# A change to a kernel

A Trainium2 kernel in Tile. Each change is traced through the code before it is run; then its result is given, and at the end why.

## The inputs

From the reference program:

~~~python
D_MODEL = 1024
BATCH = 1
SEQ = 256
DEPTH = 2
ATTN_HEADS = 16
HEAD_DIM = 64
ATTN_WIDTH = ATTN_HEADS * HEAD_DIM
IDX_HEADS = 8
IDX_DIM = 64
IDX_SCALE = (IDX_HEADS ** -0.5) * (IDX_DIM ** -0.5)
TOPK_MAX = 256
Q_BLOCK = 128
ROPE_THETA = 10000.0
D_INNER = 2 * D_MODEL
SSM_HEAD_DIM = 64
SSM_HEADS = D_INNER // SSM_HEAD_DIM
SSM_GROUPS = 4
HEADS_PER_GROUP = SSM_HEADS // SSM_GROUPS
D_STATE = 128
SSM_CONV = 4
SSM_CHUNK = 256
XBC_WIDTH = D_INNER + 2 * SSM_GROUPS * D_STATE
D_FF = 2816
FFN_CONV = 3
EPS = 1e-6
SPLITS = (ATTN_WIDTH, ATTN_WIDTH, ATTN_WIDTH, IDX_HEADS * IDX_DIM, IDX_DIM, IDX_HEADS,
          D_INNER, XBC_WIDTH, SSM_HEADS, D_MODEL, D_MODEL)
IN_WIDTH = sum(SPLITS)
SPLIT_POINTS = tuple(int(v) for v in np.cumsum(SPLITS)[:-1])
DEPTH_2 = 1
N_HEADS = D_MODEL // HEAD_DIM
N_MOBA = N_HEADS // 4
N_FOX = (N_HEADS - N_MOBA) // 2
N_DIL = N_HEADS - N_MOBA - N_FOX
N_ALIBI = N_MOBA + N_DIL
MOBA_BLOCK = 256
MOBA_TOPK = 3
MOBA_QCHUNK = 32
def setup_inputs(seed=0):
    out = dict(first_inputs(seed))
    for name, value in second_inputs(seed + 1).items():
        if name != "x":
            out[name + "_2"] = value
    return out
def setup_inputs(seed=0):
    import zlib
    import numpy as np
    out = dict(_drawn_inputs(seed))
    spreads = {}
    factors = {'q_norm_g': 7.449,
     'k_norm_g': 7.283,
     'ssm_conv_b': 8.0,
     'd_skip': 3.242,
     'ffn_conv_b': 8.0,
     'attn_norm_2': 2.978,
     'q_gain_2': 6.313,
     'k_gain_2': 6.254,
     'out_gain_2': 4.468,
     'mlp_norm_2': 3.542}
    for name, (base, spread) in spreads.items():
        noise = np.random.default_rng([zlib.crc32(name.encode()), seed]).standard_normal(out[name].shape)
        drawn = base * np.exp(spread * noise) if base else spread * noise
        out[name] = __import__('jax').numpy.asarray(drawn.astype(out[name].dtype))
    for name, factor in factors.items():
        out[name] = (out[name] * factor).astype(out[name].dtype)
    return out
~~~

## The kernel

This version passes the check below. Parts that the changes do not touch are left out, as marked.

~~~python
from contextlib import ExitStack
import numpy as np
import concourse.bass as bass
import concourse.tile as tile
from concourse import mybir
from concourse._compat import with_exitstack
F32 = mybir.dt.float32
F32R = mybir.dt.float32r
I32 = mybir.dt.int32
AF = mybir.ActivationFunctionType
OP = mybir.AluOpType
AX = mybir.AxisListType
P = 128
T = 256
TS = T + 2
D = 1024
KD = 8
HEADS = 16
HD = 64
IDX_HEADS = 8
IDX_SCALE = (8 ** -0.5) * (64 ** -0.5)
N_KEEP = 64
# ... lines 23 to 30 stand in the diff
N_DIL = 6
N_MOBA = 4
# ... lines 33 to 40 left out
PCW = _o
@with_exitstack
def block_stack(ctx: ExitStack, tc: tile.TileContext, A, out, dbg=None):
    nc = tc.nc
    pool = ctx.enter_context(tc.tile_pool(name="sb", bufs=1))
    psum = ctx.enter_context(tc.tile_pool(name="ps", bufs=1, space=bass.MemoryType.PSUM))
    def sb(shape, tag, dtype=F32, bufs=1):
        return pool.tile(list(shape), dtype, tag=tag, name=tag, bufs=bufs)
    def ps_mm():
        return psum.tile([P, 512], F32, tag="mm", name="mm", bufs=4)
    wide = {"on": False, "n": 0}
    def ps_acc():
        wide["n"] += 1
        return ps_sd() if wide["on"] and wide["n"] % 2 else ps_mm()
    def ps_sd():
        return psum.tile([P, 512], F32, tag="sd", name="sd", bufs=4)
    V, S, G, TE = nc.vector, nc.scalar, nc.gpsimd, nc.tensor
    def show(name, ap):
        if dbg is not None and name in dbg:
            nc.gpsimd.dma_start(dbg[name], ap)
# ... lines 61 to 67 stand in the diff
    ones = kc[:, 256:384]
    inv_freq = kc[:, 640:672]
    onehot = kc[0:64, 672:704]
    par = [sb([P, PCW], f"par{l}") for l in range(2)]
    par2 = sb([P, 24], "par2")
    rows = sb([P, 390], "rows")
    onehotr = sb([64, 32], "onehotr", F32R)
# ... lines 75 to 90 left out
        S.activation(a, a, AF.Exp, scale=-1.0)
        V.tensor_scalar(z, a, 2.0, None, op0=OP.add)
        V.reciprocal(z, z)
        V.tensor_tensor(z, a, z, op=OP.mult)
        V.tensor_tensor(a, z, z, op=OP.mult)
# ... lines 96 to 98 left out
        V.scalar_tensor_tensor(q, q, 1.0, z, op0=OP.add, op1=OP.mult)
# ... lines 100 to 120 left out
        V.tensor_scalar(half, ang, 0.5, None, op0=OP.mult)
        V.tensor_tensor(x2, half, half, op=OP.mult)
# ... lines 123 to 130 left out
        V.scalar_tensor_tensor(ps_, ps_, 1.0, half, op0=OP.add, op1=OP.mult)
# ... lines 132 to 136 left out
        V.scalar_tensor_tensor(sin, pc_, 1.0, ps_, op0=OP.add, op1=OP.mult)
        V.tensor_scalar(sin, sin, 2.0, None, op0=OP.mult)
        V.tensor_tensor(cos, ps_, ps_, op=OP.mult)
# ... lines 140 to 142 left out
        trig.update(cos=cos, sin=sin)
    def rope_tables(g, scale, tag):
# ... lines 145 to 147 left out
        for t in range(2):
# ... lines 149 to 153 left out
            else:
                V.scalar_tensor_tensor(ct[:, t, 0:32], cos[:, t], scale, g[:, 0:32], op0=OP.mult, op1=OP.mult)
                V.scalar_tensor_tensor(ct[:, t, 32:64], cos[:, t], scale, g[:, 32:64], op0=OP.mult, op1=OP.mult)
                V.scalar_tensor_tensor(st[:, t, 0:32], sin[:, t], -scale, g[:, 32:64], op0=OP.mult, op1=OP.mult)
# ... lines 158 to 181 stand in the diff
    def cm(ws, n_tiles, kt_n, xh, xl, evac):
# ... lines 183 to 210 stand in the diff
                    k = hf * 4 + j
                    w = slice(j * width, (j + 1) * width)
                    TE.matmul(acc[:, t], xh(k)[:, tk], wh[:, w], start=k == 0 and t == 0, stop=False)
                    TE.matmul(acc[:, t], xl(k)[:, tk], wh[:, w], start=False, stop=False)
                    TE.matmul(acc[:, t], xh(k)[:, tk], wl[:, w], start=False, stop=k == 7 and t == 1)
            if hf == 1:
                evac(acc)
# ... lines 218 to 250 stand in the diff
        dense = list(dense)
        n = sum(d[1] for d in dense)
        done = at = 0
        for g, _ in dense:
            for _ in g:
                done += 1
                while at < len(side) and at * n < done * len(side):
                    side[at]()
                    at += 1
                background()
        while at < len(side):
            side[at]()
            at += 1
    def some(g, n):
        for _ in range(n):
            next(g)
            background()
    def run(g, items=()):
        items, n = list(items), 0
        for _ in g:
            n += 1
            background()
            while items and items[0][0] <= n:
                items.pop(0)[1]()
        for i in items:
            i[1]()
    ada_work = []
    tick = {"n": 0.0, "per": 1.0}
    def pace(per):
        tick.update(n=0.0, per=per)
    later = []
    def defer(steps, f):
        later.append([steps, f])
    def background():
# ... lines 285 to 289 left out
        if ada_work and tick["n"] >= tick["per"]:
            tick["n"] -= tick["per"]
            ada_work.pop(0)()
    mods = [sb([P, 48], f"mod{l}") for l in range(2)]
    gains = [sb([P, 16], f"gain{l}") for l in range(2)]
    def pcol(l, name):
        a, b = PC[name]
        return par[l][:, a:b]
    def ada_steps(l, tags=None):
# ... lines 299 to 311 stand in the diff
                    V.scalar_tensor_tensor(gain[:, i:i + 1], mod[:, 8 + i:9 + i], 1.0, pcol(l, "norm1_g")[:, i:i + 1],
                                           op0=OP.add, op1=OP.mult)
                    return
                s = slice(2 * i, 2 * i + 2)
                V.tensor_tensor(mod[:, s], mod[:, s], par[l][:, s], op=OP.add)
                if 16 <= i < 20:
                    c = 2 * i - 32
                    V.scalar_tensor_tensor(gain[:, 8 + c:10 + c], mod[:, s], 1.0, pcol(l, "norm2_g")[:, c:c + 2],
# ... lines 320 to 322 left out
    class Norm:
        def __init__(self, n, inv_n, keep=False, then=None, lag=1):
            self.n, self.inv_n, self.seen, self.keep, self.then, self.lag = n, inv_n, 0, keep, then, lag
        def add(self, x):
            self.seen += 1
            sq = sb([P, T], "nacc" if self.seen == 1 else "t1k", bufs=2 if self.seen == 1 else 9)
# ... lines 329 to 351 stand in the diff
        def spread(self):
            pb = ps_sd()
            for t in range(2):
                TE.matmul(pb[:, t * P:(t + 1) * P], bc(self.tok[:, t:t + 1], [P, P]), ident, start=True, stop=True)
            self.rows = pb[:, 0:T]
            if self.keep:
                self.rows = sb([P, T], "nrows")
                S.copy(self.rows, pb[:, 0:T])
# ... lines 360 to 366 stand in the diff
            self.l = sb([P, KD, T], "H1", F32R)
        def add(self, k, rows, gain, shift):
            a = sb([P, T], "t1k", bufs=9)
            V.scalar_tensor_tensor(a, xT[:, k], gain[:, k:k + 1], rows, op0=OP.mult, op1=OP.mult)
            if shift is None:
                split_act(a, self.h[:, k], self.l[:, k])
                return
            S.activation(self.h[:, k], a, AF.Identity, bias=shift[:, k:k + 1])
            V.scalar_tensor_tensor(self.l[:, k], a, shift[:, k:k + 1], self.h[:, k].bitcast(F32),
                                   op0=OP.add, op1=OP.subtract)
        def all(self, rows, gain, shift):
            for k in range(KD):
                self.add(k, rows, gain, shift)
        def parts(self):
# ... lines 381 to 385 left out
        def add(self, k, gain, shift):
            h, l = self.h[:, k], self.l[:, k]
            S.activation(h[:, 0:T], xT[:, k], AF.Copy, scale=gain[:, k:k + 1])
            V.scalar_tensor_tensor(l[:, 0:T], xT[:, k], gain[:, k:k + 1], h[:, 0:T].bitcast(F32),
                                   op0=OP.mult, op1=OP.subtract)
            if shift is not None:
                c = bc(shift[:, k:k + 1], [P, 2])
                V.tensor_copy(h[:, T:TS], c)
                V.tensor_tensor(l[:, T:TS], c, h[:, T:TS].bitcast(F32), op=OP.subtract)
    def behind(norm, shifted, ev, n):
        def f(acc):
            u = sb([P, T], "t1k", bufs=9)
            V.tensor_tensor(u, acc[:, 0:T], norm.rows, op=OP.mult)
            if shifted:
                b = sb([P, 1], "sft", bufs=4)
                V.tensor_copy(b, acc[:, T:T + 1])
                S.activation(u, u, AF.Identity, bias=b)
            ev(n, u)
        return f
    def transpose_heads(src, dst, n_pairs):
        def f():
            pt = ps_sd()
            for j in range(n_pairs):
                for t in range(2):
                    TE.transpose(pt[:, j * T + t * P: j * T + (t + 1) * P], src[:, t, j * P:(j + 1) * P], ident)
            for j in range(n_pairs):
                S.copy(dst(j), pt[:, j * T:(j + 1) * T])
        defer(4, f)
    def rope(acc, nh, ct, st, res):
        a4 = acc.rearrange("p t (h d) -> p t h d", d=HD)
        w = nh * HD
        t1 = res.rearrange("p t (h d) -> p t h d", d=HD)
        t2 = sb([P, 2, 256], "rp2", bufs=2)[:, :, 0:w].rearrange("p t (h d) -> p t h d", d=HD)
        def tab(x, lo, hi):
            return bc(x[:, :, lo:hi].unsqueeze(2), [P, 2, nh, hi - lo])
        V.tensor_tensor(t1, a4, tab(ct, 0, 64), op=OP.mult)
        V.tensor_tensor(t2[:, :, :, 0:32], a4[:, :, :, 32:64], tab(st, 0, 32), op=OP.mult)
# ... lines 423 to 437 stand in the diff
            V.tensor_tensor(y.rearrange("p (t h) -> p t h", t=2), y.rearrange("p (t h) -> p t h", t=2),
                            bc(tok.unsqueeze(2), [P, 2, nh]), op=OP.mult)
        return y
    def by_head(dst, src, r, nh):
        V.tensor_tensor(dst.rearrange("p t (h d) -> p t h d", d=HD),
                        src.rearrange("p t (h d) -> p t h d", d=HD),
                        bc(r.rearrange("p (t h) -> p t h", t=2).unsqueeze(3), [P, 2, nh, HD]), op=OP.mult)
    def softmax_steps(p, qt, kt, v, logits, o_evac):
        st = {}
        def scores():
            pr = sb([P, 2, 384], "P0", bufs=2)
            nm = sb([P, 4], "nm", bufs=3)
# ... lines 450 to 497 left out
    def first_layer(l, norm, scaled):
        ws = Stream(A[f"w{l}"])
        mod, gain = mods[l], gains[l]
        rw = rows[:, l * 192:(l + 1) * 192]
        g1h = sb([P, 8], "g1h")
        nd = Normed()
        hh, hl = nd.parts()
        oa = None
        def ev_ga(n, acc):
            nonlocal oa
            if oa is None:
                oa = sb([P, KD, T], "O")
# ... lines 510 to 521 stand in the diff
        else:
            g = first(ws, [("c", P, TS)] * 4, *scaled.parts(),
                      [behind(norm, True, ev_ga, n) for n in range(4)])
            some(g, 4)
            nd.all(norm.rows, gain[:, 0:8], mod[:, 0:8])
            run(g)
        wide["on"] = False
        cwh = sb([P, 24, 4], "cwh")
        cbh = sb([P, 24], "cbh")
# ... lines 531 to 535 left out
        qk = [sb([P, T], f"Q{i}") for i in range(16)]
# ... lines 537 to 543 left out
        def ev_iq(i):
            def f(acc):
                r = sb([P, 2, 256], "rp1", bufs=3)
                rope(acc, 4, ic, is_, r)
# ... lines 548 to 553 stand in the diff
            transpose_heads(r, lambda p: ikt, 1)
            V.tensor_scalar(iw, acc[:, :, 64:72], IDX_SCALE, None, op0=OP.mult)
            V.tensor_tensor(dtu, acc[:, :, 72:104], bc(rw[:, 0:32].unsqueeze(1), [P, 2, 32]), op=OP.add)
        qr = [None] * 4
        def ev_q(i):
            def f(acc):
                qr[i] = head_rstd(acc, 4)
                x = sb([P, 2, 256], "rp1", bufs=3)
                rope(acc, 4, qc, qs_, x)
                transpose_heads(x, lambda p: qk[2 * i + p], 2)
            return f
        def ev_k(i):
            def f(acc):
                r = head_rstd(acc, 4)
                x = sb([P, 2, 256], "rp1", bufs=3)
                rope(acc, 4, kc_, ks_, x)
                by_head(x, x, r, 4)
                transpose_heads(x, lambda p: qk[8 + 2 * i + p], 2)
            return f
        def ev_v(i):
# ... lines 574 to 586 stand in the diff
                r = slice(h % 2 * HD, (h % 2 + 1) * HD)
                sc = ps_sd()
                TE.matmul(sc[:, 0:P], iqt[r, h // 2, 0:P], ikt[r, 0:P], start=True, stop=True)
                TE.matmul(sc[:, P:384], iqt[r, h // 2, P:T], ikt[r, 0:T], start=True, stop=True)
                rl = sb([P, 384], "rp2", bufs=2)
                S.activation(rl, sc[:, 0:384], AF.Relu)
                for t in range(2):
                    o, w = SPAN[t]
                    prev = cneg[:, T - w:T] if h == 0 else work[t]
# ... lines 596 to 612 stand in the diff
            ath[p] = sb([P, T], f"Q{p}", F32R)
            atl[p] = sb([P, T], f"Q{8 + p}", F32R)
            split_act(po, ath[p], atl[p])
        def logits(p, t, j, sc, dst, nm, sm):
            o, w = SPAN[t]
            h4 = 2 * p % 4 + j
# ... lines 619 to 626 stand in the diff
            ch = n + 16 if n < 8 else n - 8
            dst = bcm[:, n] if n < 8 else xs[ch // 8][:, ch % 8]
            c = sb([P, T], "t1k", bufs=9)
            S.activation(c, acc, AF.Identity, scale=cwh[:, ch, 3:4], bias=cbh[:, ch:ch + 1])
# ... lines 631 to 633 left out
            th = sb([P, T], "t1k", bufs=9)
# ... lines 635 to 637 left out
            th = sb([P, T], "t1k", bufs=9)
# ... lines 639 to 642 left out
        weave([(group(i), 6) for i in range(1, 4)] + [(cm(ws, 24, 8, hh, hl, ev_xbc), 24)], side)
# ... lines 644 to 648 left out
        core = {}
        def steps_dt():
# ... lines 651 to 654 left out
            ae = sb([P, 32], "ae")
            S.activation(ae, rw[:, 32:64], AF.Exp)
            a2 = sb([P, 2, 2, 32], "a2")
# ... lines 658 to 663 stand in the diff
            csf = sb([64, T], "csf")
            S.copy(csf, pc[0:64, 0:T])
# ... lines 666 to 677 stand in the diff
                TE.matmul(pcb[:, 0:T], bcm[:, g, 0:P], bcm[:, 4 + g], start=True, stop=True)
                TE.matmul(pcb[:, T:384], bcm[:, g, P:T], bcm[:, 4 + g, P:T], start=True, stop=True)
# ... lines 680 to 683 left out
                for t in range(2):
                    px = ps_sd()
# ... lines 686 to 688 left out
                    V.tensor_tensor(xd[:, t].rearrange("p (h d) -> p h d", d=HD),
                                    px.rearrange("p (h d) -> p h d", d=HD),
                                    bc(core["dt"][:, t, 8 * g:8 * g + 8].unsqueeze(2), [P, 8, HD]), op=OP.mult)
                core.update(cb=cb, xd=xd)
            return f
        def pair(c):
            w = {}
            def weights():
                pd = ps_sd()
# ... lines 698 to 705 stand in the diff
                V.tensor_tensor(e, e, bc(core["cb"].unsqueeze(1), [P, 2, 384]), op=OP.mult)
                w["w"], w["xd"] = e, core["xd"]
            def product():
                py = ps_sd()
                for j in range(2):
                    h = 2 * c + j
                    r = slice(j * HD, (j + 1) * HD)
                    hc = slice((h % 8) * HD, (h % 8 + 1) * HD)
# ... lines 714 to 718 left out
        def group_items(g):
            a, b = zip(*[pair(c) for c in range(4 * g, 4 * g + 4)])
            return [group_start(g), a[0], a[1], b[0], a[2], b[1], a[3], b[2], b[3]]
        def group_end(g):
            def then(rows):
                if g % 2 == 0:
                    yl.append(sb([P, KD, T], ("B2", "B3")[g // 2], F32R))
                for c in range(4 * g, 4 * g + 4):
                    x = xs[c // 8][:, c % 8]
                    V.scalar_tensor_tensor(x, x, gs[:, c:c + 1], rows, op0=OP.mult, op1=OP.mult)
# ... lines 729 to 735 stand in the diff
        gs = sb([P, 16], "gs")
        V.tensor_scalar(gs, pcol(l, "ssm_g"), 0.5, None, op0=OP.mult)
        tg = {}
        def ev_gate(n, acc):
            th = sb([P, T], "tg", bufs=3)
            S.activation(th, acc, AF.Tanh, scale=0.5)
# ... lines 742 to 755 stand in the diff
            show("oa", oa[:, 0]), show("y0", xs[0][:, 0]), show("dt", core["dt"]), show("ncs", core["ncs"])
        mh = sb([P, KD, T], "S0", F32R)
        ml = sb([P, KD, T], "S1", F32R)
        def ev_os(i):
            def f(n, acc):
                k = 2 * i + n
                b = sb([P, T], "t1k", bufs=9)
                V.scalar_tensor_tensor(b, tg[n], 1.0, acc, op0=OP.add, op1=OP.mult)
# ... lines 764 to 780 stand in the diff
        if l == 0:
            show("x_mid", xT)
        nd = Normed()
        hh, hl = nd.parts()
        fwh = sb([P, 22, 3], "fwh")
        fbh = sb([P, 22], "fbh")
# ... lines 787 to 791 left out
        def ev_up(n, acc):
# ... lines 793 to 795 left out
            c = sb([P, T], "t1k", bufs=9)
# ... lines 797 to 803 left out
            th = sb([P, T], "t1k", bufs=9)
# ... lines 805 to 807 left out
            split_act(th, ph[i], pl[i])
        pace(1e9)
        g = first(ws, [("c", P, TS)] * 4, *sc.parts(), [behind(norm, True, ev_up, n) for n in range(4)])
        some(g, 4)
        nd.all(norm.rows, gain[:, 8:16], mod[:, 24:32])
        ph = hi_tiles(22, ("M",))
# ... lines 814 to 820 stand in the diff
            norm2.add(xT[:, n])
            if l == 0:
# ... lines 823 to 829 stand in the diff
    def second_layer(norm, sc):
        tabs = sb([P, 3, T], "cact")
        nc.sync.dma_start(tabs, A["tables"])
        dist, dist_dil, mult_dil = tabs[:, 0], tabs[:, 1], tabs[:, 2]
        ws = Stream(A["w2"])
        nd = Normed()
        hh, hl = nd.parts()
        qk = [sb([P, T], f"Q{i}") for i in range(16)]
# ... lines 838 to 843 left out
            def f(acc):
                r = head_rstd(acc, 4, late and late.tok)
                x = sb([P, 2, 256], "rp1", bufs=3)
                V.tensor_tensor(x, acc, bc(gains[:, which, i * 256:(i + 1) * 256].unsqueeze(1), [P, 2, 256]),
                                op=OP.mult)
                by_head(x, x, r, 4)
                transpose_heads(x, lambda p: qk[8 * which + 2 * i + p], 2)
            return f
        def ev_v(i, late=None):
            def f(acc):
                dst = v[:, :, i * 256:(i + 1) * 256]
                if late is None:
                    S.copy(dst, acc)
                    return
                for t in range(2):
                    S.activation(dst[:, t], acc[:, t], AF.Copy, scale=late.tok[:, t:t + 1])
            return f
        g = first(ws, [("t", 256)] * 3, *sc.parts(), [ev_qk(0, 0, norm), ev_qk(0, 1, norm), ev_v(0, norm)])
        some(g, 8)
        nd.all(norm.rows, par2[:, 0:8], None)
        run(g)
        gf = sb([P, 3, T], "O")
        def ev_g(n, acc):
# ... lines 867 to 874 stand in the diff
                w = slice(6 * k, 6 * k + 6)
                TE.matmul(acc, wh[:, w], hh(k), start=k == 0, stop=False)
                TE.matmul(acc, wh[:, w], hl(k), start=False, stop=False)
                TE.matmul(acc, wl[:, w], hh(k), start=False, stop=k == 7)
            ft = sb([6, T], "t1k", bufs=9)
            S.copy(ft, acc)
            gate["ft"] = ft
        def forget_log():
# ... lines 883 to 894 left out
        def forget_sums():
# ... lines 896 to 899 left out
            cum = sb([32, T], "csf")
            S.copy(cum, pc[0:32, 0:T])
            gate["cum"] = cum
        def forget_tables():
# ... lines 904 to 915 left out
        def o_evac(p, po):
            S.copy(y[:, p], po)
        def logits(p):
            def f(p, t, j, sc, dst, nm, sm):
# ... lines 920 to 936 left out
                else:
                    S.activation(dst, dst, AF.Exp, bias=nm)
                    V.scalar_tensor_tensor(dst, dst, 1.0, mult_dil[:, lo:T], op0=OP.mult, op1=OP.mult,
                                           accum_out=sm)
# ... lines 941 to 945 left out
        yl = [None] * KD
        def group_norm(a, b):
            def then(rows):
                for k in range(a, b):
                    V.scalar_tensor_tensor(y[:, k], y[:, k], og[:, k:k + 1], rows, op0=OP.mult, op1=OP.mult)
                    if a == 2:
                        V.scalar_tensor_tensor(y[:, k], gf[:, k - 2], 1.0, y[:, k], op0=OP.add, op1=OP.mult)
                    yh[k] = sb([P, T], f"Q{k}", F32R)
# ... lines 954 to 960 stand in the diff
        def group_steps():
            for i, evs in ((1, (0, 1)), (2, (0, 1)), (1, (2,)), (3, (0, 1)), (2, (2,)), (3, (2,))):
                for e in evs:
# ... lines 964 to 977 stand in the diff
            norm.add(xT[:, n])
            sc.add(n, par2[:, 16:24], None)
        wide["on"] = True
        run(first(ws, [("c", P, T)] * 4, lambda k: yh[k], lambda k: yl[k],
                  [lambda acc, n=n: ev_out(n, acc[:, 0:T]) for n in range(4)]))
        run(cm(ws, 4, 8, lambda k: yh[k], lambda k: yl[k], lambda n, acc: ev_out(n + 4, acc)))
        show("x2", xT)
        nd = Normed()
        hh, hl = nd.parts()
        ph = pl = None
        def ev_up(n, acc):
            r = sb([P, T], "t1k", bufs=9)
# ... lines 990 to 994 left out
        nd.all(norm.rows, par2[:, 16:24], None)
        ph = hi_tiles(32, ("S0", "S1"))
        pl = lo_tiles(32, ("B2", "B3", "M", "O"))
        run(g)
        run(cm(ws, 28, 8, hh, hl, lambda n, acc: ev_up(n + 4, acc)))
        def ev_down(n, acc):
            V.tensor_tensor(xT[:, n], acc, xT[:, n], op=OP.add)
# ... lines 1002 to 1010 stand in the diff
def _cm(w, tiles=None):
    k, n = w.shape
    b = w.reshape(k // P, P, n // P, P).transpose(1, 2, 0, 3)
    if tiles is not None:
        b = b[:, tiles]
    return b.reshape(P, -1)
def _first(ws):
    return _tm(np.concatenate(ws, axis=1))
def _tm(w):
    return w.reshape(KD, P, -1).transpose(1, 0, 2).reshape(P, -1)
def _cols(v):
    return v.reshape(-1, P).T
# ... lines 1023 to 1033 stand in the diff
    up = i["w_up"][l]
    parts += [_first([i["w_out"][l][:, 128 * n:128 * n + 128] for n in range(4)]), _cm(i["w_out"][l], [4, 5, 6, 7]), _first([up[:, 128 * n:128 * n + 128] for n in (0, 22, 1, 23)]),
              _cm(up, [t for n in range(2, 22) for t in (n, 22 + n)]), _cm(i["w_down"][l])]
    return np.concatenate(parts, axis=1)
def _pack_second(i):
    w = i["w_in_2"][0]
    parts = [_first([w[:, c:c + 256] for c in (0, 1024, 2048)]), _tm(w[:, 3072:3078])]
    parts += [_tm(w[:, 1024 * c + 256 * j:1024 * c + 256 * j + 256])
# ... lines 1042 to 1045 left out
    return np.concatenate(parts, axis=1)
# ... lines 1047 to 1065 left out
def _layout(i):
# ... lines 1067 to 1072 left out
    rows = []
# ... lines 1074 to 1103 left out
~~~

## The check

Each version is built for the chip and then run in the instruction-level simulator with its race detector on. The run must end, and the outputs must be finite and agree with the reference within bounds. A version can fail by a data race, a semaphore race, a deadlock, NaN or inf, wrong values, a read of memory that it has not written, or a refusal by the build. The simulator fills memory that was never written with NaN and refuses most reads of bytes that still belong to an earlier tile. Tile gives a tile its slot at its first write; tiles of one tag take their slots in the order in which the code first writes them, while other ready work may be reordered; a deadlock over slots is found when the kernel is built.

## Change 1, to the kernel above

~~~diff
--- before.py
+++ after.py
@@ -23,8 +23,9 @@
 SSM_HEADS = 32
 D_FF = 2816
 EPS = 1e-6
-RAW = 3
+RAW = 5
 WB = 4
+WL = 5
 NEG = -1e30
 TAKEN = -3e38
 SPAN = ((0, P), (P, T))
@@ -61,7 +62,6 @@
     def bc(ap, shape):
         return ap.broadcast_to(list(shape))
     kc = sb([P, 704], "kc")
-    nc.sync.dma_start(kc, A["consts"])
     ident = kc[:, 0:128]
     tri_ones = kc[:, 128:384]
     cneg = kc[:, 384:640]
@@ -158,24 +158,22 @@
                 V.scalar_tensor_tensor(st[:, t, 32:64], sin[:, t], scale, g[:, 0:32], op0=OP.mult, op1=OP.mult)
         return ct, st
     cact = sb([P, 1024], "cact")
-    ctmp = sb([P, 2, 1024], "raw", bufs=RAW)[:, 0]
+    ctmp = sb([P, 1024], "raw", bufs=RAW)
     nc.sync.dma_start(cact, A["c"].partition_broadcast(P))
     S.activation(ctmp, cact, AF.Tanh, scale=0.5)
     V.scalar_tensor_tensor(cact, ctmp, 1.0, cact, op0=OP.add, op1=OP.mult)
     class Stream:
         def __init__(self, ap):
             self.ap, self.at = ap, 0
-        def load(self, n):
-            raw = sb([P, 2048], "raw", bufs=RAW)
-            nc.sync.dma_start(raw[:, 0:n], self.ap[:, self.at:self.at + n])
+        def split(self, n):
+            raw = sb([P, 1024], "raw", bufs=RAW)[:, 0:n]
+            nc.sync.dma_start(raw, self.ap[:, self.at:self.at + n])
             self.at += n
-            return raw
-    def split(raw, n):
-        wh = sb([P, 1024], "wh", F32R, WB)
-        wl = sb([P, 1024], "wl", F32R, WB)
-        S.copy(wh[:, 0:n], raw)
-        V.tensor_tensor(wl[:, 0:n], raw, wh[:, 0:n].bitcast(F32), op=OP.subtract)
-        return wh, wl
+            wh = sb([P, 1024], "wh", F32R, WB)[:, 0:n]
+            wl = sb([P, 1024], "wl", F32R, WL)[:, 0:n]
+            S.copy(wh, raw)
+            V.tensor_tensor(wl, raw, wh.bitcast(F32), op=OP.subtract)
+            return wh, wl
     def split_act(src, hi, lo):
         S.copy(hi, src)
         V.tensor_tensor(lo, src, hi.bitcast(F32), op=OP.subtract)
@@ -183,28 +181,24 @@
         total, at = n_tiles * kt_n, 0
         acc = None
         while at < total:
-            nb = min(16, total - at)
-            raw = ws.load(nb * 128)
-            for h0 in range(0, nb, 8):
-                hb = min(8, nb - h0)
-                wh, wl = split(raw[:, h0 * 128:(h0 + hb) * 128], hb * 128)
-                for b in range(hb):
-                    n, k = divmod(at, kt_n)
-                    if k == 0:
-                        acc = ps_acc()[:, 0:T]
-                    w = slice(b * 128, b * 128 + 128)
-                    TE.matmul(acc, wh[:, w], xh(k), start=k == 0, stop=False)
-                    TE.matmul(acc, wh[:, w], xl(k), start=False, stop=False)
-                    TE.matmul(acc, wl[:, w], xh(k), start=False, stop=k == kt_n - 1)
-                    if k == kt_n - 1:
-                        evac(n, acc)
-                    at += 1
-                yield
+            nb = min(8, total - at)
+            wh, wl = ws.split(nb * 128)
+            for b in range(nb):
+                n, k = divmod(at, kt_n)
+                if k == 0:
+                    acc = ps_acc()[:, 0:T]
+                w = slice(b * 128, b * 128 + 128)
+                TE.matmul(acc, wh[:, w], xh(k), start=k == 0, stop=False)
+                TE.matmul(acc, wh[:, w], xl(k), start=False, stop=False)
+                TE.matmul(acc, wl[:, w], xh(k), start=False, stop=k == kt_n - 1)
+                if k == kt_n - 1:
+                    evac(n, acc)
+                at += 1
+            yield
     def tm(ws, width, xh, xl, evac):
-        raw = ws.load(8 * width)
         acc = ps_mm()[:, 0:2 * width].rearrange("p (t n) -> p t n", t=2)
         for hf in range(2):
-            wh, wl = split(raw[:, hf * 4 * width:(hf + 1) * 4 * width], 4 * width)
+            wh, wl = ws.split(4 * width)
             for t in range(2):
                 tk = slice(t * P, t * P + P)
                 for j in range(4):
@@ -218,33 +212,28 @@
             yield
     def first(ws, items, xh, xl, evacs):
         total = sum(i[1] for i in items)
-        per = min(KD, 2048 // total)
-        part = max(1, 1024 // total)
+        per = min(KD, max(1, 1024 // total))
         acc = [ps_acc() for _ in items]
         for k0 in range(0, KD, per):
-            raw = ws.load(per * total)
-            for k1 in range(0, per, part):
-                m = min(part, per - k1)
-                wh, wl = split(raw[:, k1 * total:(k1 + m) * total], m * total)
-                for j in range(m):
-                    k = k0 + k1 + j
-                    o = j * total
-                    for a, it in zip(acc, items):
-                        w = slice(o, o + it[1])
-                        o += it[1]
-                        if it[0] == "c":
-                            c = slice(0, it[2])
-                            TE.matmul(a[0:it[1], c], wh[:, w], xh(k)[:, c], start=k == 0, stop=False)
-                            TE.matmul(a[0:it[1], c], wh[:, w], xl(k)[:, c], start=False, stop=False)
-                            TE.matmul(a[0:it[1], c], wl[:, w], xh(k)[:, c], start=False, stop=k == KD - 1)
-                            continue
-                        for t in range(2):
-                            tk = slice(t * P, t * P + P)
-                            b = a[:, t * it[1]:(t + 1) * it[1]]
-                            TE.matmul(b, xh(k)[:, tk], wh[:, w], start=k == 0 and t == 0, stop=False)
-                            TE.matmul(b, xl(k)[:, tk], wh[:, w], start=False, stop=False)
-                            TE.matmul(b, xh(k)[:, tk], wl[:, w], start=False, stop=k == KD - 1 and t == 1)
-                yield
+            wh, wl = ws.split(per * total)
+            for k in range(k0, k0 + per):
+                o = (k - k0) * total
+                for a, it in zip(acc, items):
+                    w = slice(o, o + it[1])
+                    o += it[1]
+                    if it[0] == "c":
+                        c = slice(0, it[2])
+                        TE.matmul(a[0:it[1], c], wh[:, w], xh(k)[:, c], start=k == 0, stop=False)
+                        TE.matmul(a[0:it[1], c], wh[:, w], xl(k)[:, c], start=False, stop=False)
+                        TE.matmul(a[0:it[1], c], wl[:, w], xh(k)[:, c], start=False, stop=k == KD - 1)
+                        continue
+                    for t in range(2):
+                        tk = slice(t * P, t * P + P)
+                        b = a[:, t * it[1]:(t + 1) * it[1]]
+                        TE.matmul(b, xh(k)[:, tk], wh[:, w], start=k == 0 and t == 0, stop=False)
+                        TE.matmul(b, xl(k)[:, tk], wh[:, w], start=False, stop=False)
+                        TE.matmul(b, xh(k)[:, tk], wl[:, w], start=False, stop=k == KD - 1 and t == 1)
+            yield
         for a, it, ev in zip(acc, items, evacs):
             ev(a[0:it[1]] if it[0] == "c" else a[:, 0:2 * it[1]].rearrange("p (t n) -> p t n", t=2))
     def weave(dense, side):
@@ -299,13 +288,18 @@
         ws = Stream(A[f"ada{l}"])
         mod, gain = mods[l], gains[l]
         def step(i):
-            def f():
-                raw = sb([P, 2, 1024], tags[i], bufs=1) if tags else sb([P, 2, 1024], "raw", bufs=RAW)
-                nc.sync.dma_start(raw.rearrange("p a b -> p (a b)"), ws.ap[:, i * 2048:(i + 1) * 2048])
+            def f(between=None):
+                if tags:
+                    raw = sb([P, 2, 1024], tags[i])
+                    nc.sync.dma_start(raw.rearrange("p a b -> p (a b)"), ws.ap[:, i * 2048:(i + 1) * 2048])
                 for j in range(2):
                     n = i + 8 * j if i < 8 else 2 * i + j
-                    V.scalar_tensor_tensor(raw[:, j], raw[:, j], 0.5, cact, op0=OP.mult, op1=OP.mult,
-                                           accum_out=mod[:, n:n + 1])
+                    w = raw[:, j] if tags else sb([P, 1024], "raw", bufs=RAW)
+                    if not tags:
+                        nc.sync.dma_start(w, ws.ap[:, (2 * i + j) * 1024:(2 * i + j + 1) * 1024])
+                    V.scalar_tensor_tensor(w, w, 0.5, cact, op0=OP.mult, op1=OP.mult, accum_out=mod[:, n:n + 1])
+                if between:
+                    between()
                 if i < 8:
                     m, b_ = [x.rearrange("p (a b) -> p a b", b=8)[:, :, i] for x in (mod[:, 0:16], par[l][:, 0:16])]
                     V.tensor_tensor(m, m, b_, op=OP.add)
@@ -329,23 +323,22 @@
             S.activation(sq, x, AF.Square)
             if self.seen == 1:
                 self.acc = sq
-            elif self.seen < self.n:
+            else:
                 G.tensor_tensor(self.acc, self.acc, sq, op=OP.add)
-            if self.seen < self.n:
-                return
-            self.last = sq
-            if self.then is None:
-                self.sums()
-                self.spread()
-                return
-            defer(self.lag, self.sums)
-            defer(self.lag + 1, self.spread)
+            if self.seen == self.n:
+                defer(self.lag, self.sums)
+                defer(self.lag + 1, self.spread)
+        def all(self, x):
+            sq = sb([P, KD, T], "H1")
+            S.activation(sq, x, AF.Square)
+            self.acc = sb([P, T], "nacc", bufs=2)
+            V.tensor_reduce(self.acc, sq.rearrange("p k t -> p t k"), AX.X, OP.add)
+            self.sums()
+            self.spread()
         def sums(self):
             ss = ps_sd()
-            for i, a in enumerate((self.acc, self.last)):
-                for t in range(2):
-                    TE.matmul(ss[:, t:t + 1], a[:, t * P:(t + 1) * P], ones[:, 0:1],
-                              start=i == 0 and t == 0, stop=i == 1 and t == 1)
+            for t in range(2):
+                TE.matmul(ss[:, t:t + 1], self.acc[:, t * P:(t + 1) * P], ones[:, 0:1], start=t == 0, stop=t == 1)
             v = sb([P, 2], "nv", bufs=2)
             V.tensor_scalar(v, ss[:, 0:2], self.inv_n, EPS, op0=OP.mult, op1=OP.add)
             self.tok = rsqrt(v, 2)
@@ -360,7 +353,6 @@
             if self.then is not None:
                 self.then(self.rows)
     xT = sb([P, KD, T], "X")
-    nc.scalar.dma_start(xT, A["xT"])
     class Normed:
         def __init__(self):
             self.h = sb([P, KD, T], "H0", F32R)
@@ -423,15 +415,13 @@
         V.tensor_tensor(t2[:, :, :, 32:64], a4[:, :, :, 0:32], tab(st, 32, 64), op=OP.mult)
         G.tensor_tensor(t1, t1, t2, op=OP.add)
     def head_rstd(acc, nh, tok=None):
-        w = nh * HD
-        sq = sb([P, 2, 256], "rp2", bufs=2)[:, :, 0:w]
-        if tok is None:
-            S.activation(sq, acc, AF.Square)
-        else:
-            for t in range(2):
-                S.activation(sq[:, t], acc[:, t], AF.Square, scale=tok[:, t:t + 1])
+        sq = sb([P, 2, 256], "rp2", bufs=2)
         v = sb([P, 2 * nh], "hv", bufs=2)
-        V.tensor_reduce(v, sq.rearrange("p t (h d) -> p (t h) d", d=HD), AX.X, OP.add)
+        for t in range(2):
+            for h in range(nh):
+                c = slice(h * HD, (h + 1) * HD)
+                S.activation(sq[:, t, c], acc[:, t, c], AF.Square, scale=1.0 if tok is None else tok[:, t:t + 1],
+                             accum_out=v[:, t * nh + h:t * nh + h + 1])
         V.tensor_scalar(v, v, 1.0 / HD, EPS, op0=OP.mult, op1=OP.add)
         y = rsqrt(v, 2 * nh)
         if tok is not None:
@@ -510,12 +500,21 @@
             S.activation(oa[:, n], acc, AF.Tanh, scale=0.5)
         if scaled is None:
             steps = ada_steps(0, ["S0", "S1", "M", "O", "B2", "B3", "S0", "S1"])
-            g = first(ws, [("c", P, T)] * 4, hh, hl, [lambda acc, n=n: ev_ga(n, acc[:, 0:T]) for n in range(4)])
+            wide.update(on=True, n=0)
+            g = first(ws, [("c", P, T)] * 8, hh, hl, [lambda acc, n=n: ev_ga(n, acc[:, 0:T]) for n in range(8)])
+            xn = [sb([P, T], f"Q{k}") for k in range(KD)]
+            def norm_x():
+                nc.sync.dma_start(xT, A["xT"])
+                nc.sync.dma_start(kc, A["consts"])
+                nc.sync.dma_start(par[0], A["par0"])
+                norm.all(xT)
+                for k in range(KD):
+                    V.tensor_tensor(xn[k], xT[:, k], norm.rows, op=OP.mult)
             for k in range(KD):
-                steps[k]()
-                nd.add(k, norm.rows, gain[:, 0:8], mod[:, 0:8])
-                if k % 2 == 1:
-                    next(g)
+                steps[k](norm_x if k == 0 else None)
+                S.activation(xn[k], xn[k], AF.Identity, scale=gain[:, k:k + 1], bias=mod[:, k:k + 1])
+                split_act(xn[k], nd.h[:, k], nd.l[:, k])
+                next(g)
             run(g)
             constants()
             rotary()
@@ -548,6 +547,15 @@
                 transpose_heads(r, lambda p: iqt[:, 2 * i + p], 2)
             return f
         def ev_misc(acc):
+            x = sb([P, T], "t1k", bufs=9)
+            S.copy(x[0:104], acc[:, 0:T])
+            def f():
+                pt = ps_sd()
+                for t in range(2):
+                    TE.transpose(pt[:, t * 104:(t + 1) * 104], x[0:104, t * P:(t + 1) * P], ident[0:104, 0:104])
+                misc(pt[:, 0:208].rearrange("p (t n) -> p t n", t=2))
+            defer(2, f)
+        def misc(acc):
             r = sb([P, 2, 256], "rp1", bufs=3)
             rope(acc[:, :, 0:64], 1, ic, is_, r[:, :, 0:64])
             G.tensor_copy(r[:, :, 64:128], r[:, :, 0:64])
@@ -574,13 +582,18 @@
             def f(acc):
                 S.copy(v[:, :, i * 256:(i + 1) * 256], acc)
             return f
+        ada_work.extend(ada_steps(l)[8:24])
+        if l == 0:
+            ada_work.extend(ada_steps(1)[0:8])
+        pace(3)
         for i in range(2):
             run(tm(ws, 256, hh, hl, ev_iq(i)))
-        run(tm(ws, 104, hh, hl, ev_misc))
+        run(first(ws, [("c", 104, T)], hh, hl, [ev_misc]))
         def group(i):
             for ev in (ev_q(i), ev_k(i), ev_v(i)):
                 yield from tm(ws, 256, hh, hl, ev)
         run(group(0))
+        pace(1e9)
         work = [b3[:, 1920:2048], b3[:, 1664:1920]]
         def index_scores(h):
             def f():
@@ -596,17 +609,19 @@
                     V.scalar_tensor_tensor(work[t], rl[:, o:o + w], iw[:, t, h:h + 1], prev,
                                            op0=OP.mult, op1=OP.add)
             return f
-        def keep(t):
+        def keep(t, part):
             def f():
                 o, w = SPAN[t]
-                for _ in range(N_KEEP // 8):
+                for _ in range(2):
                     m8 = sb([P, 8], "m8", bufs=2)
                     V.max(m8, work[t])
                     V.match_replace(work[t], m8, work[t], TAKEN)
+                if part < N_KEEP // 16 - 1:
+                    return
                 V.tensor_scalar(work[t], work[t], -2e38, -NEG, op0=OP.is_gt, op1=OP.mult)
                 V.tensor_tensor(amask[:, o:o + w], work[t], cneg[:, T - w:T], op=OP.subtract)
             return f
-        side = [index_scores(h) for h in range(IDX_HEADS)] + [keep(0), keep(1)]
+        side = [index_scores(h) for h in range(IDX_HEADS)] + [keep(t, i) for i in range(N_KEEP // 16) for t in range(2)]
         ath = [None] * 8
         atl = [None] * 8
         def o_evac(p, po):
@@ -619,8 +634,11 @@
             V.tensor_tensor_reduce(dst, sc, amask[:, o:o + w], qr[p // 2][:, 4 * t + h4:4 * t + h4 + 1], 3e38,
                                    op0=OP.add, op1=OP.min, accum_out=nm)
             S.activation(dst, dst, AF.Exp, scale=-1.0, bias=nm, accum_out=sm)
+        steps = [softmax_steps(p, qk[p], qk[8 + p], v, logits, o_evac) for p in range(8)]
+        side.append(steps[0][0])
         for p in range(8):
-            side += softmax_steps(p, qk[p], qk[8 + p], v, logits, o_evac)
+            side += [steps[p + 1][0]] if p < 7 else []
+            side += steps[p][1:]
         xs = [sb([P, KD, T], f"S{i}") for i in range(2)]
         bcm = sb([P, KD, T], "M")
         def ev_xbc(n, acc):
@@ -658,6 +676,9 @@
             for t in range(2):
                 for d in range(2):
                     V.scalar_tensor_tensor(a2[:, t, d], dt[:, t], -1.0, ae, op0=OP.mult, op1=OP.mult)
+            core.update(dt=dt, a2=a2)
+        def steps_sums():
+            a2 = core["a2"]
             pc = ps_sd()
             TE.matmul(pc[0:64, 0:T], a2[:, 0].rearrange("p a b -> p (a b)"), tri_ones, start=True, stop=False)
             TE.matmul(pc[0:64, P:T], a2[:, 1].rearrange("p a b -> p (a b)"), tri_ones[:, 0:P], start=False, stop=True)
@@ -666,12 +687,15 @@
             cs2 = sb([64, T], "cs2", F32R)
             V.tensor_copy(cs2, csf)
             V.tensor_tensor(cs2[32:64], csf[32:64], cs2[32:64].bitcast(F32), op=OP.subtract)
+            core.update(csf=csf, cs2=cs2)
+        def steps_turned():
+            csf = core["csf"]
             pn = ps_sd()
             for t in range(2):
                 TE.transpose(pn[:, t * 32:(t + 1) * 32], csf[0:32, t * P:(t + 1) * P], ident[0:32, 0:32])
             ncs = sb([P, 2, 32], "ncs")
             V.tensor_scalar(ncs.rearrange("p a b -> p (a b)"), pn[:, 0:64], -1.0, None, op0=OP.mult)
-            core.update(dt=dt, cs2=cs2, ncs=ncs)
+            core.update(ncs=ncs)
         def group_start(g):
             def f():
                 pcb = ps_sd()
@@ -698,8 +722,11 @@
                 e = sb([P, 2, 384], "P0", bufs=2)
                 for j in range(2):
                     h = 2 * c + j
+                    TE.matmul(pd[:, j * T:(j + 1) * T], bc(onehotr[:, h:h + 1], [64, P]), core["cs2"],
+                              start=True, stop=True)
+                for j in range(2):
+                    h = 2 * c + j
                     p = pd[:, j * T:(j + 1) * T]
-                    TE.matmul(p, bc(onehotr[:, h:h + 1], [64, P]), core["cs2"], start=True, stop=True)
                     S.activation(e[:, j, 0:T], p, AF.Abs, bias=core["ncs"][:, 0, h:h + 1])
                     S.activation(e[:, j, T:384], p[:, P:T], AF.Abs, bias=core["ncs"][:, 1, h:h + 1])
                 S.activation(e, e, AF.Exp, scale=-1.0)
@@ -729,7 +756,7 @@
                     yh.append(sb([P, T], f"Q{c}", F32R))
                     split_act(x, yh[c], yl[c // 8][:, c % 8])
             def f():
-                nm = Norm(4, 0.25 / 512, then=then)
+                nm = Norm(4, 0.25 / 512, then=then, lag=2)
                 for c in range(4 * g, 4 * g + 4):
                     nm.add(xs[c // 8][:, c % 8])
             return f
@@ -742,14 +769,14 @@
             tg[n % 2] = th
         def ev_oa(n, acc):
             V.scalar_tensor_tensor(oa[:, n], oa[:, n], 1.0, acc, op0=OP.add, op1=OP.mult)
-        side = [steps_dt] + group_items(0) + group_items(1)
-        ada_work.extend(ada_steps(l)[8:24])
-        if l == 0:
-            ada_work.extend(ada_steps(1)[0:8])
-        pace(3.4 if l == 0 else 3.6)
-        weave([(cm(ws, 4, 8, hh, hl, lambda n, acc: ev_ga(4 + n, acc)), 4),
-               (cm(ws, 8, 8, lambda k: ath[k], lambda k: atl[k], ev_oa), 8)], side)
+        side = [steps_dt, steps_sums, steps_turned] + group_items(0) + group_items(1)
+        pace(4)
+        dense = [(cm(ws, 8, 8, lambda k: ath[k], lambda k: atl[k], ev_oa), 8)]
+        if l > 0:
+            dense.insert(0, (cm(ws, 4, 8, hh, hl, lambda n, acc: ev_ga(4 + n, acc)), 4))
+        weave(dense, side)
         side = group_items(2) + group_items(3)
+        pace(8)
         items = [(1 + 14 * i // 17, f) for i, f in enumerate(side)] + [(4 * g + 4, group_end(g)) for g in range(4)]
         run(cm(ws, 16, 8, hh, hl, ev_z), sorted(items, key=lambda x: x[0]))
         if l == 0:
@@ -764,17 +791,19 @@
                 G.tensor_tensor(oa[:, k], oa[:, k], b, op=OP.add)
                 split_act(oa[:, k], mh[:, k], ml[:, k])
             return f
+        pace(3)
         for i in range(4):
             run(cm(ws, 2, 8, hh, hl, ev_gate))
             run(cm(ws, 2, 16, lambda k: yh[k], lambda k: yl[k // 8][:, k % 8], ev_os(i)))
         V.tensor_scalar(g1h, mod[:, 16:24], 0.5, None, op0=OP.mult)
-        norm = Norm(KD, 1.0 / D, True, lambda r: None, 2)
+        norm = Norm(KD, 1.0 / D, True, lag=3)
         sc = Scaled(("M", "O"))
         def ev_out(n, acc):
             V.scalar_tensor_tensor(xT[:, n], acc, g1h[:, n:n + 1], xT[:, n], op0=OP.mult, op1=OP.add)
             norm.add(xT[:, n])
             sc.add(n, gain[:, 8:16], mod[:, 24:32])
         wide["on"] = True
+        pace(4)
         run(first(ws, [("c", P, T)] * 4, lambda k: mh[:, k], lambda k: ml[:, k],
                   [lambda acc, n=n: ev_out(n, acc[:, 0:T]) for n in range(4)]))
         run(cm(ws, 4, 8, lambda k: mh[:, k], lambda k: ml[:, k], lambda n, acc: ev_out(n + 4, acc)))
@@ -814,7 +843,7 @@
         pl = lo_tiles(22, ("B2", "B3", "S0"))
         run(g)
         run(cm(ws, 40, 8, hh, hl, lambda n, acc: ev_up(n + 4, acc)))
-        norm2 = Norm(KD, 1.0 / D, True, lambda r: None, 2)
+        norm2 = Norm(KD, 1.0 / D, True, lag=3)
         sc = Scaled(("S1", "O"))
         def ev_down(n, acc):
             V.scalar_tensor_tensor(xT[:, n], acc, mod[:, 40 + n:41 + n], xT[:, n], op0=OP.mult, op1=OP.add)
@@ -823,7 +852,7 @@
                 sc.add(n, gains[1][:, 0:8], mods[1][:, 0:8])
             else:
                 sc.add(n, par2[:, 0:8], None)
-        pace(2)
+        pace(3)
         run(cm(ws, 8, 22, lambda k: ph[k], lambda k: pl[k], ev_down))
         show(f"x{l}", xT)
         return norm2, sc
@@ -867,8 +896,7 @@
             S.activation(gf[:, n], acc, AF.Tanh, scale=0.5)
         wide["on"] = False
         gate = {}
-        raw = ws.load(48)
-        wh, wl = split(raw[:, 0:48], 48)
+        wh, wl = ws.split(48)
         def forget_logits():
             acc = ps_sd()[0:6, 0:T]
             for k in range(KD):
@@ -954,7 +982,7 @@
                     yl[k] = sb([P, T], f"Q{8 + k}", F32R)
                     split_act(y[:, k], yh[k], yl[k])
             def f():
-                nm = Norm(b - a, 1.0 / (128 * (b - a)), then=then)
+                nm = Norm(b - a, 1.0 / (128 * (b - a)), then=then, lag=2 if b < KD else 1)
                 for k in range(a, b):
                     nm.add(y[:, k])
             return f
@@ -964,14 +992,14 @@
                     yield from tm(ws, 256, hh, hl, ev_v(i) if e == 2 else ev_qk(i, e))
             yield from cm(ws, 3, 8, hh, hl, ev_g)
         pair = [softmax_steps(p, qk[p], qk[8 + p], v, logits(p), o_evac) for p in range(8)]
-        at = {0: (4, 5, 6), 1: (5, 6, 7), 2: (8, 11, 12), 3: (9, 12, 13), 4: (12, 17, 18), 5: (14, 18, 19),
-              6: (18, 19, 20), 7: (19, 20, 21)}
+        at = {0: (4, 6, 7), 1: (5, 7, 8), 2: (8, 11, 12), 3: (10, 12, 13), 4: (12, 17, 18), 5: (14, 18, 19),
+              6: (18, 20, 21), 7: (19, 21, 22)}
         items = [(at[p][i], pair[p][i]) for p in range(8) for i in range(3)]
-        items += [(1, forget_logits), (2, forget_log), (4, forget_sums), (5, forget_tables),
-                  (9, group_norm(0, 2)), (19, group_norm(2, 5)), (21, group_norm(5, 8))]
+        items += [(1, forget_logits), (3, forget_log), (6, forget_sums), (7, forget_tables),
+                  (9, group_norm(0, 2)), (19, group_norm(2, 5)), (23, group_norm(5, 8))]
         run(group_steps(), sorted(items, key=lambda x: x[0]))
         show("y2", y)
-        norm = Norm(KD, 1.0 / D, True, lambda r: None, 2)
+        norm = Norm(KD, 1.0 / D, True, lag=3)
         sc = Scaled(("S1", "O"))
         def ev_out(n, acc):
             V.tensor_tensor(xT[:, n], acc, xT[:, n], op=OP.add)
@@ -1002,9 +1030,6 @@
             nc.scalar.dma_start(out[:, n], xT[:, n])
         run(cm(ws, 8, 32, lambda k: ph[k], lambda k: pl[k], ev_down))
     norm, scaled = Norm(KD, 1.0 / D, True), None
-    for k in range(KD):
-        norm.add(xT[:, k])
-    nc.sync.dma_start(par[0], A["par0"])
     for l in range(2):
         norm, scaled = first_layer(l, norm, scaled)
     second_layer(norm, scaled)
@@ -1023,11 +1048,11 @@
 def _pack_first(i, l):
     w = i["w_in"][l]
     ga, gm = w[:, 8808:9832], w[:, 9832:10856]
-    parts = [_first([ga[:, 128 * n:128 * n + 128] for n in range(4)]), _tm(w[:, 3072:3328]), _tm(w[:, 3328:3584]),
+    parts = [_first([ga[:, 128 * n:128 * n + 128] for n in range(4 if l else 8)]), _tm(w[:, 3072:3328]), _tm(w[:, 3328:3584]),
              _tm(np.concatenate([w[:, 3584:3656], w[:, 8776:8808]], axis=1))]
     parts += [_tm(w[:, c + 256 * j:c + 256 * j + 256]) for j in range(4) for c in (0, 1024, 2048)]
     parts += [_cm(w[:, 5704:8776], list(range(16, 24)) + list(range(16)))]
-    parts += [_cm(ga, [4, 5, 6, 7]), _cm(i["w_attn_o"][l])]
+    parts += ([_cm(ga, [4, 5, 6, 7])] if l else []) + [_cm(i["w_attn_o"][l])]
     parts.append(_cm(w[:, 3656:5704]))
     for j in range(4):
         parts += [_cm(gm, [2 * j, 2 * j + 1]), _cm(i["w_ssm_o"][l], [2 * j, 2 * j + 1])]
~~~

### Trace

1. The diff, in order.
 - Constants: `RAW` 3→5, new `WL = 5`.
 - `kc`, `xT` and `par[0]` DMAs leave the start and go into `norm_x`.
 - `ctmp` and stream tiles: tag `raw` becomes `[P, 1024]`; `ws.split` replaces `load` + `split`; `wl` gets 5 slots.
 - `cm`, `tm`, `first`: one load per split.
 - `ada_steps`: per-half `raw` tiles, plus a `between` hook.
 - `Norm`: all squares go into `acc`; `add` always defers; new `all` (tags `H1`, `nacc`).
 - `head_rstd`: 2·nh ACT squares with `accum_out`.
 - Layer 0 opening: eight accumulators, `xn` in `Q0..Q7`.
 - `ev_misc`: column form plus a transpose in an `sd` bank.
 - `ada_work` is extended earlier and the paces change; `keep` is cut in four; softmax steps are shifted; `steps_dt` is split in three; `pair` matmuls are regrouped.
 - Lags, item positions in `second_layer`, packing.

2. Space. `raw` goes from 3×8 KiB to 5×4 KiB = 20 KiB, and `wl` from 16 to 20 KiB. The sum stays at 40 KiB. `xn`, `sq` and `x` use existing tags at existing sizes (`[P,T]`, `[P,KD,T]`, `[P,T]`). No growth.

3. Split sizes against packing. `first` with 8×128: total 1024, per 1, eight splits. With 4×128: per 2, four splits. With 3×256: per 1, eight. With 104: `1024 // 104` = 9, capped at 8, one split of 832. All divide KD, and the packed order is k-major, so `o = (k - k0) * total` fits. `cm` totals (16, 32, 64, 176, 192, ...) are multiples of 8. Layer 0 packs eight `ga` tiles and drops `_cm(ga, [4..7])`; the kernel inserts that `cm` only for `l > 0`, before `w_attn_o`. The order agrees.

4. Are `kc`, `xT` or `par[0]` read before `norm_x`? `steps[0](norm_x)` computes two `mod` columns from `cact` and its own tile, then calls `between()`, and only then reads `par[l][:, 0:16]` and `norm1_g`. `sums` reads `ones` and `spread` reads `ident`, both after the DMAs. `constants()` and `rotary()` come after. Lines 75 to 90 are left out, so a top-level read of `kc` there cannot be excluded, but no printed line makes one.

5. `sq` in `norm.all` uses tag `H1`, and `nd.l` was declared on `H1` earlier. Does that cross? The slot goes out at first write: `sq` is written in step 0, `nd.l[:, 0]` after `steps[0]` returns. `sq` is dead after the reduce, so `nd.l` then takes the slot. The rearranged reduce `"p k t -> p t k"` over X sums k, giving `[P, T]`. `keep` is True, so `rows` is copied to SBUF and the bank is freed.

6. PSUM for eight accumulators. `wide.update(on=True, n=0)`: n = 1,3,5,7 take `sd`, the others `mm`, four each. The body of `first` runs only at the first `next(g)`, after `sums` and `spread` have used their two `sd` tiles. Until `run(g)` nothing else asks for PSUM: the steps, activation and `split_act` use SBUF. After the eighth yield `run(g)` goes straight to the evacuations. No cycle.

7. `xn`: V writes `x*rows`, ACT does scale=gain, bias=mod in place, giving `x*rows*gain + shift` as before. Both scalars are `[P,1]` SBUF columns written by step k. The Trainium skill's ScalarE page allows pointer scale and bias.

8. `head_rstd`: column `t * nh + h` matches the former `(t h)` order; 64 elements are summed per instruction in fp32. The ScalarE page lists an accumulator output and PSUM operands as legal. Closed.

9. `ev_misc`: `x[0:104]` is `[104, 256]`; two transposes against `ident[0:104,0:104]` fill `pt[:, 0:208]`, 832 bytes of one bank. But is `ikt` ready for `index_scores(0)`, which the weave calls at done = 1, before its first background? The body of `background` is partly left out; taken as counting one per call, the following holds. `first` yields once, then evacuates, so `defer(2, f)` counts from `group(0)`. That group has 6 yields. `f` runs at its background 2 and defers the `ikt` transpose by 4, to background 6. That is the last call before the weave: just in time. Queue order is iq1 (2), misc (2), q (5), ikt (6), k (7), monotonic.

10. Does `ada_work` finish in time? Layer 0 has 24 steps. pace(3): 4 + 1 + 6 = 11 calls, 3 steps. pace(4): 8 calls, 2. pace(8): 16 calls, 2. pace(3): 4×6 = 24 calls, 8. Total 15 before `g1h` and `ev_out`; these need indices 0..11 (`mod` 16:32, `gain` 8:16 from i = 16..19). pace(4): 4 + 4 calls, 2 more, total 17. So layer 1's step 0 is done. In `ev_down` with pace(3), tile n is evacuated after 2, 5, 8, 10, 13, 16, 19, 21 backgrounds, when 0, 1, 2, 3, 4, 5, 6, 7 further steps are done. Tile n needs step n of layer 1: met exactly each time. Layer 1: 3 + 3 + 2 + 8 = 16 of 16 before `g1h`.

11. Norm lag 3. The last add is followed by one background from that yield and four from `some(g, 4)`. Sums run at 3 and spread at 4, before `nd.all(norm.rows, ...)`. The first of `second_layer` gives nine. Closed.

12. Group lag 2 in the first layer. `group_end(3)` runs after background 16; sums fall on the second call of `cm(ws, 2, 8)`, spread on the first call of `cm(ws, 2, 16)`. That `cm` has read only k = 0..7 by then; k = 8..15 follow `then`, which fills `yh[12..15]`. In time.

13. Second layer. `group_steps` yields 18 + 3 = 21, so items 22 and 23 run in the trailing loop, in order. `group_norm(2,5)` from 19: sums at 21, spread at the first background of `first`, before k = 2,3. `group_norm(5,8)`, lag 1: spread at background 2, before k = 4,5. `forget_tables` at 7 precedes pair 2 at 8. `sd` there: two accumulators plus pb, ss, pb, five tiles on four slots; the third takes a freed slot, as slots come from a free pool, and pb is released by V work that needs no later matmul.

14. Weave order. Side is 8 + 8 + 24 items. Scores(0) is index 16, after the last `keep(1, 3)`, which writes `amask`. Scores(p+1) runs before the rest of p, so at most two `P0` tiles live, and `bufs=2`. Scores(6), index 32, comes at done 34, long after group 3's k transpose near 19. `keep` does 4×2 rounds of 8 per half, still 64.

15. `pair`: the second `start=True` clears the bank's bits, not data (the Trainium skill's PSUM page), and the first half is already complete. The `steps_*` functions hand over `a2`, `csf`, `cs2` and `ncs` through `core` in list order. Closed.

16. Weighing: no fault was found. The riskiest new access is `sc.add(n, gains[1], mods[1])` under the new pace, closed by `pace(3)` with 22 yields; next comes `ikt` at background 6. Both hold with no spare call, which leaves some risk in the left-out lines of `background` and in lines 75 to 90. The forecast is a pass.

Verdict before the run: it passes the check (chance of passing: 84 in 100).

### Result

The version passed the check.

## Why change 1 passed

A near version deadlocked:

~~~text
DeadlockException: Deadlock detected!
Tile sd_132 (needed by I-157, InstMatmult from kernel.py::225) is waiting for a slot of tag 'sd' (without tag= or offset=, a tile's tag is its name) of pool 'ps' (bufs=3); all of that tag's slots are held by sd_126, sd_128, sd_130.
Tile wh_288 (needed by I-289, InstTensorCopy from kernel.py::173) is waiting for a slot of tag 'wh' (without tag= or offset=, a tile's tag is its name) of pool 'sb' (bufs=4); all of that tag's slots are held by wh_136, wh_174, wh_212, wh_250.
[cut]
~~~

From that version to this one:

~~~diff
--- before.py
+++ after.py
@@ -24,6 +24,7 @@
 D_FF = 2816
 EPS = 1e-6
-RAW = 10
+RAW = 5
 WB = 4
+WL = 5
 NEG = -1e30
 TAKEN = -3e38
@@ -48,5 +49,5 @@
         return pool.tile(list(shape), dtype, tag=tag, name=tag, bufs=bufs)
     def ps_mm():
-        return psum.tile([P, 512], F32, tag="mm", name="mm", bufs=5)
+        return psum.tile([P, 512], F32, tag="mm", name="mm", bufs=4)
     wide = {"on": False, "n": 0}
     def ps_acc():
@@ -54,5 +55,5 @@
         return ps_sd() if wide["on"] and wide["n"] % 2 else ps_mm()
     def ps_sd():
-        return psum.tile([P, 512], F32, tag="sd", name="sd", bufs=3)
+        return psum.tile([P, 512], F32, tag="sd", name="sd", bufs=4)
     V, S, G, TE = nc.vector, nc.scalar, nc.gpsimd, nc.tensor
     def show(name, ap):
@@ -170,5 +171,5 @@
             self.at += n
             wh = sb([P, 1024], "wh", F32R, WB)[:, 0:n]
-            wl = raw.bitcast(F32R)
+            wl = sb([P, 1024], "wl", F32R, WL)[:, 0:n]
             S.copy(wh, raw)
             V.tensor_tensor(wl, raw, wh.bitcast(F32), op=OP.subtract)
~~~

The easiest place to break is the layer 0 opening, which now opens eight accumulators at once: `acc = [ps_acc() for _ in items]` with `[("c", P, T)] * 8`. All eight stay live until every k is done, because only the closing loop calls `ev`.

After `wide.update(on=True, n=0)`, `ps_acc` sends counts 1, 3, 5 and 7 to `sd` and 2, 4, 6 and 8 to `mm`. So `sd` needs four slots at once, and `bufs=4` on `sd` gives exactly that. The `mm` four also fit, and 4 + 4 fills the eight PSUM banks.

The near version had `mm` 5 and `sd` 3. Its message names `sd_132` waiting on a matmul, with `sd_126`, `sd_128` and `sd_130` holding all three slots. The steps of two in those numbers fit the alternation. The fourth `sd` accumulator can get a slot only after an earlier one is evacuated, which needs the later matmuls. The four `wh` slots then stay held, because each of those tiles still has its matmul into that accumulator to come, so `wh_288` waits as well; it is the other side of the cycle, since the earlier accumulators need its matmuls before they can be evacuated.

The rule, that a tile waits until a slot of its tag is free, comes from the message. The one spare bank of the near version's five `mm` banks does not help, since tags do not share slots. The earlier `sums` and `spread` banks are taken before the first `next(g)` and are released without it.

On a chip. No chip run of this version is shown, and a pass in the simulator leaves that open.

The trace in hindsight. Step 6 decided the case: it counted four `sd` and four `mm` accumulators and noted that nothing else asks for PSUM meanwhile, which is exactly where the near version stopped. Step 16 ranked the ada pacing and `ikt` as riskier, while the only failure shown came from the place step 6 closed.

Steps 9 to 13 count deferred calls through the partly left-out `background`, taking one count per call; step 4 left open a read of `kc` in unprinted lines. The pass settles that neither broke this version in the simulator, not that each assumed count is exact.

To carry over. When a change opens more accumulators that all stay live to the end of a k loop, count how many fall on each PSUM tag under the allocator's alternation and compare that with the tag's own `bufs`, not with the total of banks.
